# A change to a kernel

A Trainium2 kernel in Tile. Each change is traced through the code before it is run; then its result is given, and at the end why.

## The inputs

From the reference program:

~~~python
D_MODEL = 1024
BATCH = 1
SEQ = 1024
DEPTH = 1
N_META = 16
BLOCK = 128
HEAD_DIM = 64
ROPE_THETA = 10000.0
EPS = 1e-6
NEG_INF = -1e30
SA_HEADS = 8
SA_KV_HEADS = 1
TOPK_MAX = 256
IDX_HEADS = 4
IDX_DIM = 64
SW_HEADS = 8
SW_KV_HEADS = 2
WINDOW = 128
D_FF = 2816
IN_SIZES = (
    SA_HEADS * HEAD_DIM,
    SA_KV_HEADS * HEAD_DIM,
    SA_KV_HEADS * HEAD_DIM,
    IDX_HEADS * IDX_DIM,
    IDX_DIM,
    IDX_HEADS,
    SW_HEADS * HEAD_DIM,
    SW_KV_HEADS * HEAD_DIM,
    SW_KV_HEADS * HEAD_DIM,
    D_MODEL,
    D_MODEL,
)
IN_WIDTH = int(sum(IN_SIZES))
IN_SPLITS = tuple(int(v) for v in np.cumsum(IN_SIZES)[:-1])
kernel_name = "hybrid_dsa_swa_sink_macaron_meta"
_drawn_inputs = setup_inputs
def setup_inputs(seed: int = 0) -> dict:
    key = jax.random.key(seed)
    ks = jax.random.split(key, 20)
    f32 = jnp.float32
    nrm = lambda k, shape, fan_in: jax.random.normal(k, shape, f32) * (fan_in ** -0.5)
    gain = lambda k, shape: 1.0 + 0.01 * jax.random.normal(k, shape, f32)
    L = DEPTH
    return {
        "x": jax.random.normal(ks[0], (BATCH, SEQ, D_MODEL), f32),
        "meta_tokens": jax.random.normal(ks[1], (N_META, D_MODEL), f32),
        "norm_ffn1": gain(ks[2], (L, D_MODEL)),
        "w_ffn1_gate": nrm(ks[3], (L, D_MODEL, D_FF), D_MODEL),
        "w_ffn1_up": nrm(ks[4], (L, D_MODEL, D_FF), D_MODEL),
        "w_ffn1_down": nrm(ks[5], (L, D_FF, D_MODEL), D_FF),
        "norm_mix": gain(ks[6], (L, D_MODEL)),
        "w_in": nrm(ks[7], (L, D_MODEL, IN_WIDTH), D_MODEL),
        "sinks": 0.5 * jax.random.normal(ks[8], (L, SW_HEADS), f32),
        "w_branch_sparse": nrm(ks[9], (L, SA_HEADS * HEAD_DIM, D_MODEL), SA_HEADS * HEAD_DIM),
        "w_branch_swa": nrm(ks[10], (L, SW_HEADS * HEAD_DIM, D_MODEL), SW_HEADS * HEAD_DIM),
        "w_out": nrm(ks[11], (L, D_MODEL, D_MODEL), D_MODEL),
        "norm_ffn2": gain(ks[12], (L, D_MODEL)),
        "w_ffn2_gate": nrm(ks[13], (L, D_MODEL, D_FF), D_MODEL),
        "w_ffn2_up": nrm(ks[14], (L, D_MODEL, D_FF), D_MODEL),
        "w_ffn2_down": nrm(ks[15], (L, D_FF, D_MODEL), D_FF),
        "norm_final": gain(ks[16], (D_MODEL,)),
    }
def setup_inputs(seed=0):
    import zlib
    import numpy as np
    out = dict(_drawn_inputs(seed))
    spreads = {}
    factors = {'norm_ffn1': 8.0, 'norm_mix': 8.0, 'sinks': 8.0, 'norm_ffn2': 8.0, 'norm_final': 5.712}
    for name, (base, spread) in spreads.items():
        noise = np.random.default_rng([zlib.crc32(name.encode()), seed]).standard_normal(out[name].shape)
        drawn = base * np.exp(spread * noise) if base else spread * noise
        out[name] = __import__('jax').numpy.asarray(drawn.astype(out[name].dtype))
    for name, factor in factors.items():
        out[name] = (out[name] * factor).astype(out[name].dtype)
    return out
~~~

## The kernel

This version passes the check below. Parts that the changes do not touch are left out, as marked.

~~~python
import heapq
import re
from contextlib import ExitStack
import numpy as np
import concourse.bass as bass
import concourse.tile as tile
from concourse import mybir
from concourse._compat import with_exitstack
F16 = mybir.dt.float16
F32 = mybir.dt.float32
I32 = mybir.dt.int32
U16 = mybir.dt.uint16
AF = mybir.ActivationFunctionType
ALU = mybir.AluOpType
P = 128
D = 1024
KD = D // P
SEQ = 1024
META = 16
T = META + SEQ
DFF = 2816
NF = DFF // P
# ... lines 23 to 28 left out
EPS = 1e-6
BYTES = {F16: 2, F32: 4, I32: 4, U16: 2}
WS = 256.0
HS = 0.25
HW = (528, 512)
HS0 = (0, 528, 1040)
SUB_ALL = (((0, 272), (272, 528)), ((0, 512),))
SUB_TOK = (((0, 512),), ((0, 512),))
F_GROUPS = ((0, 6), (6, 12), (12, 18), (18, 22))
class View:
    def __init__(self, base, ops, shape, dt):
        self.base, self.ops, self.shape, self.dt = base, ops, tuple(shape), dt
    def _with(self, op, shape, dt=None):
        return View(self.base, self.ops + (op,), shape, dt or self.dt)
    def __getitem__(self, idx):
        ops = self.ops or (("box", idx),)
        shape = np.broadcast_to(np.int8(0), self.shape)[idx].shape
        return View(self.base, ops + (lambda x: x[idx],), shape, self.dt)
    def rearrange(self, pattern, **sizes):
        def groups(text):
            return [(a or b).split() for a, b in re.findall(r"\(([^)]*)\)|(\S+)", text)]
        left, right = (groups(side) for side in pattern.split("->"))
        size = dict(sizes)
        for names, n in zip(left, self.shape):
# ... lines 53 to 55 left out
                    size[a] = n // known
        shape = [int(np.prod([size[a] for a in names])) for names in right]
        return self._with(lambda x: x.rearrange(pattern, **sizes), shape)
    def bitcast(self, dt):
        n = self.shape[-1] * BYTES[self.dt] // BYTES[dt]
        return self._with(lambda x: x.bitcast(dt), self.shape[:-1] + (n,), dt)
# ... lines 62 to 68 stand in the diff
        res = []
        for i, n in zip(idx, self.base.shape):
            if isinstance(i, int):
                res.append((i % n, i % n + 1))
            elif isinstance(i, slice) and (i.step in (None, 1)):
                a, b, _ = i.indices(n)
                res.append((a, b))
            else:
                res.append((0, n))
        return res
    def get(self):
        x = self.base.real()
        for op in self.ops:
            if not isinstance(op, tuple):
                x = op(x)
        return x
class Lazy(View):
    def __init__(self, shape, dt, make, key, bufs, whole):
        View.__init__(self, self, (), shape, dt)
        self.make, self.key, self.bufs, self.whole = make, key, bufs, whole
# ... lines 89 to 95 stand in the diff
        return self.made
TABLES = {AF.Sqrt: 0, AF.Silu: 1, AF.Exp: 2, AF.Tanh: 2, AF.Sign: 2}
def overlap(a, b):
    return a is None or b is None or all(x0 < y1 and y0 < x1 for (x0, x1), (y0, y1) in zip(a, b))
class Engine:
    def __init__(self, plan, name, real):
        self.__dict__.update(plan=plan, name=name, real=real)
    def __getattr__(self, op):
        return lambda *a, **k: self.plan.add(self, op, a, k)
class Plan:
    def __init__(self, nc, tc):
        self.nc, self.tc, self.on = nc, tc, False
        for name, real in (("tensor", "PE"), ("vector", "DVE"), ("scalar", "ACT"), ("gpsimd", "POOL"), ("sync", "SP")):
            setattr(self, name, Engine(self, real, getattr(nc, name)))
        self.items, self.old = [], []
        self.shift = 0
    def tile(self, pool, shape, dt, tag, name, bufs, psum=False):
# ... lines 113 to 118 left out
        shape = (outs or ins)[0].shape
# ... lines 120 to 147 left out
    def add(self, engine, op, args, kw):
        if not self.on:
            give = lambda x: x.get() if isinstance(x, View) else x
            return getattr(engine.real, op)(*[give(a) for a in args], **{k: give(v) for k, v in kw.items()})
        outs = [a for a in args[:1]] + [kw[k] for k in ("out", "accum_out") if k in kw]
        ins = list(args[1:]) + [v for k, v in kw.items() if k not in ("out", "accum_out")]
        outs = [o for o in outs if isinstance(o, View)]
        ins = [o for o in ins if isinstance(o, View)]
        i = len(self.items)
        busy, done = self.cost(engine.name, op, outs, ins)
        if engine.name == "ACT" and "accum_out" in kw:
            busy, done = busy + 0.1, done + 0.19
        deps, new = set(), []
        for views, write in ((ins, False), (outs, True)):
# ... lines 162 to 170 stand in the diff
                    b.first = i
                    if b.made is None:
# ... lines 173 to 180 stand in the diff
    def run(self, keep=(), margin=0.25, early=0.0):
        items, names = self.items, ("PE", "DVE", "ACT", "POOL", "SP")
        count = len(items)
        kept = {id(t.base) for t in keep}
        waits = [0] * count
        users = [[] for _ in range(count)]
        ready = [0.0] * count
        dies = [[] for _ in range(count)]
        queues, free = {}, {}
        tiles = {}
        for i, it in enumerate(items):
            for j in it[6]:
                users[j].append(i)
            waits[i] = len(it[6]) + len(it[7])
            for b in it[7]:
                queues.setdefault(b.key, []).append((i, b))
                free.setdefault(b.key, [-early] * b.bufs)
                tiles[id(b)] = b
        for b in {id(b): b for b in self.old + [t.base for t in keep if t.base.made is not None]}.values():
            if b.key in free and free[b.key]:
# ... lines 201 to 208 stand in the diff
        now = {e: [] for e in names}
        clock = dict.fromkeys(names, 0.0)
        clock["SP"] = -early
        wire = [-early]
        pool_till, table = 0.0, None
        order, when = [], [0.0] * count
        def settle(i):
            e = items[i][0].name
            heapq.heappush(future[e], (ready[i], items[i][8], i))
        def grant(key):
            q, f = queues.get(key, ()), free[key]
# ... lines 220 to 230 left out
        for key in list(queues):
            grant(key)
        while len(order) < count:
            best = None
            for e in names:
                while future[e] and future[e][0][0] <= clock[e]:
                    _, p, i = heapq.heappop(future[e])
# ... lines 238 to 240 left out
                elif future[e]:
                    t = future[e][0][0]
                else:
                    continue
                if best is None or t < best[0]:
                    best = t, e
            t, e = best
# ... lines 248 to 254 stand in the diff
                    busy, done = busy + 1.3, done + 1.3
            clock[e] = t + busy
            end = t + done
            if e == "POOL" and op != "tensor_copy":
                pool_till = end
            if e == "SP":
                size = done - 2.2
                wire[0] = max(wire[0], t + 1.5) + size
                end = wire[0] + 1.2
            when[i] = t
            order.append(i)
            for j in users[i]:
                f = items[j][0].name
                lag = 0.04 if f == e else 0.07 + (margin if f == "PE" else 0.0)
                at = t if f == e == "PE" else end + lag
                ready[j] = max(ready[j], at)
                waits[j] -= 1
# ... lines 272 to 279 stand in the diff
        give = lambda x: x.get() if isinstance(x, View) else x
        with self.tc.manual_schedule(engines=ORDERED):
            for i in order:
# ... lines 283 to 289 stand in the diff
    out = []
    for c0, c1 in subs:
        if (c1 - c0) % P:
            out.append((c0, c0 + META))
            c0 += META
        while c0 < c1:
            out.append((c0, c0 + P))
            c0 += P
    return out
@with_exitstack
def layer_kernel(ctx: ExitStack, tc: tile.TileContext, xT, gains, wgu1, wd1, win, wvi, wbs, wbw, wout,
                 wgu2, wd2, sinks, rope, m_swa0, m_swa, m_sp0, eye, out):
    nc = Plan(tc.nc, tc)
    cst = ctx.enter_context(tc.tile_pool(name="cst", bufs=1))
    big = ctx.enter_context(tc.tile_pool(name="big", bufs=1))
    dram = ctx.enter_context(tc.tile_pool(name="dram", bufs=1, space=bass.MemoryType.DRAM))
    ph = {}
    def new(pool, shape, dt, tag=None, name=None, bufs=1):
        return nc.tile(pool, shape, dt, tag or name, name, bufs, pool is ph.get("ps"))
    def open_phase(name):
        ph["stack"] = ExitStack()
        ph["sb"] = ph["stack"].enter_context(tc.tile_pool(name="sb" + name, bufs=1))
        ph["ps"] = ph["stack"].enter_context(
            tc.tile_pool(name="ps" + name, bufs=1, space=bass.MemoryType.PSUM))
# ... lines 314 to 316 left out
    def hp(shape, dt, name):
        return new(big, shape, dt, tag="hp", name=name, bufs=36)
    def ntmp(name):
        return new(big, [P, 528], F32, tag="nt", name=name, bufs=2)
    def tmp(shape, dt, name):
        return new(big, shape, dt, tag="late", name=name, bufs=8)
    atmp = tmp
    def mcst(shape, dt, name, bufs=1):
        return new(ph["sb"], shape, dt, tag=name, name=name, bufs=bufs)
    def mmps(name):
        return new(ph["ps"], [P, 512], F32, tag="mm", name=name, bufs=3)
    def qkps(name):
        return new(ph["ps"], [P, 512], F32, tag="qk", name=name, bufs=2)
    def trps(name):
        if not ph["mix"]:
            return new(ph["ps"], [P, ph["S"], 512], F32, tag="w", name=name, bufs=8 // ph["S"])[:, 0, :]
        return new(ph["ps"], [P, 512], F32, tag="tr", name=name, bufs=2)
    def small(w, name):
        pool = cst if name.startswith("n_") else ph["sb"]
        return new(pool, [P, w], F32, tag=name, name=name, bufs=2)
    def ptile(name):
# ... lines 338 to 352 stand in the diff
        st = new(big, [P, 1024], F32, tag="wst", name="wst", bufs=2)
        nc.sync.dma_start(st[:, :n], src)
        return st
    def split_w(sp, st, n):
        nc.scalar.activation(sp[:, 0, :n], st[:, :n], AF.Copy, scale=WS)
        nc.vector.scalar_tensor_tensor(sp[:, 1, :n], st[:, :n], WS, sp[:, 0, :n],
                                       op0=ALU.mult, op1=ALU.subtract)
    def wsp_tile():
        return new(big, [P, 2, 1024], F16, tag="wsp", name="wsp", bufs=4)
    def load_w(src, n, st=None):
        if st is None:
            st = load_raw(src, n)
        sp = wsp_tile()
        nc.shift = -300
        split_w(sp, st, n)
        nc.shift = 0
        return sp
    def mm3(ps, w, wcols, xt, xcols, start, stop):
        nc.tensor.matmul(ps, w[:, 0, wcols], xt[:, 0, xcols], start=start, stop=False)
        nc.tensor.matmul(ps, w[:, 0, wcols], xt[:, 1, xcols], start=False, stop=False)
        nc.tensor.matmul(ps, w[:, 1, wcols], xt[:, 0, xcols], start=False, stop=stop)
# ... lines 374 to 377 left out
    def square_into(k, hk, acc):
        w = hk.shape[1]
        if k == 0:
            nc.scalar.activation(acc[:, :w], hk, AF.Square)
        else:
            sq = ntmp("sq")
            nc.scalar.activation(sq[:, :w], hk, AF.Square)
            nc.vector.tensor_add(acc[:, :w], acc[:, :w], sq[:, :w])
    def new_acc():
        return new(big, [P, 528], F32, tag="acc", name="acc", bufs=2)
    def norm_stats(acc, subs):
        bl = blocks_of(subs)
        nb = len(bl)
        ps = trps("nsum")
        for j, (b0, _) in enumerate(bl):
            nc.tensor.matmul(ps[:, j:j + 1], acc[:, b0:b0 + P], ones, start=True, stop=True)
        a = small(8, "n_a")
        nc.vector.tensor_scalar(a[:, :nb], ps[:, :nb], 1.0 / D, EPS, op0=ALU.mult, op1=ALU.add)
        r = small(8, "n_r")
# ... lines 397 to 407 stand in the diff
        for s0, s1 in subs:
            ps = trps("nbc")
            for j, (b0, b1) in enumerate(bl):
                if s0 <= b0 < s1:
                    nc.tensor.matmul(ps[:, b0 - s0:b1 - s0], r[:, j:j + 1].to_broadcast([P, P]),
                                     ident[:, :b1 - b0], start=True, stop=True)
            res.append((s0, s1, ps))
        return res
    def fpage(shape, dt, name):
        return new(ph["sb"], shape, dt, tag="fp", name=name, bufs=19)
    def ftmp(name):
        return new(ph["sb"], [P, 528], F32, tag="ft", name=name, bufs=6)
    def fbtmp(name):
        return new(ph["sb"], [P, 528], F32, tag="fb", name=name, bufs=5)
    def wide(name):
        return new(ph["ps"], [P, ph["S"], 512], F32, tag="w", name=name, bufs=8 // ph["S"])
    def norm_u(r, hs, gi, subs, keep=False, saved=None):
        width = hs[0].shape[1]
        u = [hp([P, 2, width], F16, "u") for _ in range(KD)]
        rb = hp([P, width], F32, "rb") if keep else None
        for s0, s1, ps in norm_bcast(r, subs):
            w = s1 - s0
            for k in (range(KD) if saved is None else (0, 4, 1, 5, 2, 6, 3, 7)):
                if saved is not None and k % 4 < 2:
                    t = saved[k] = ftmp("un")
                else:
                    t = ntmp("un")
                nc.vector.scalar_tensor_tensor(t[:, :w], hs[k][:, s0:s1], g_all[:, gi, k:k + 1], ps[:, :w],
                                               op0=ALU.mult, op1=ALU.mult)
                nc.scalar.activation(u[k][:, 0, s0:s1], t[:, :w], AF.Copy)
                nc.vector.tensor_sub(u[k][:, 1, s0:s1], t[:, :w], u[k][:, 0, s0:s1])
            if keep:
                nc.scalar.activation(rb[:, s0:s1], ps[:, :w], AF.Copy)
        return (u, rb) if keep else u
    def ffn(u, rb, hs, gi, wgu, wd, other_half, passes, saved, before_passes):
        S = ph["S"]
        wa = hs[0][0].shape[1] // S
        wb = 512 // S
        va = lambda t: t[:, :S * wa].rearrange("p (s w) -> p s w", s=S)
        vb = lambda t: t[:, :512].rearrange("p (s w) -> p s w", s=S)
        def split_x(dst, src):
            nc.scalar.activation(dst[:, 0, :], src, AF.Copy)
            nc.vector.tensor_sub(dst[:, 1, :], src, dst[:, 0, :])
# ... lines 451 to 460 left out
        made = [0]
# ... lines 462 to 466 left out
            for s, c0, c1 in halves_of(x):
                proj(ps[:, s, :c1 - c0], w, tiles, c0, c1)
        def pview(ps, x):
            return ps[:, :, :wa] if x == 0 else ps[:, 0:1, :512]
        def tview(t, x):
# ... lines 472 to 478 stand in the diff
                    weights[0] = wide_weights(*jobs[0][1:3])
                    fetch(1)
                    t_blocks.extend(make_t())
                for i in range(2):
                    pg = wide("pg")
                    plain(pg, ws[2 * i], u[x], x)
                    s = fbtmp("silu")
                    nc.scalar.activation(tview(s, x), pview(pg, x), AF.Silu, scale=1.0 / WS)
                    if (x, i) == (0, 1):
                        other_half()
                    pu = wide("pu")
                    plain(pu, ws[2 * i + 1], u[x], x)
                    nc.vector.scalar_tensor_tensor(tview(s, x), pview(pu, x), HS / WS, tview(s, x),
                                                   op0=ALU.mult, op1=ALU.mult)
                    vals[2 * i + x] = s
            return vals
# ... lines 495 to 500 left out
        WT = (512, S * wa, 512, S * wa)
        def make_t():
# ... lines 503 to 512 left out
            for i in range(4):
                (a1, a2), (b1, b2) = firsts[i], (saved.get(k) or gained(ftmp("tu"), 1, k) for k in (i, i + 4))
                if a1 is None:
                    a1, a2 = [gained(hp([P, 528], F32, "tu"), 0, k) for k in (i, i + 4)]
                tiles = a1, b1, a2, b2
                for lst, t, n in zip(res, combine(*tiles, ftmp("t1")), WT):
                    dst = fpage([P, 2, n], F16, "tb")
# ... lines 520 to 531 left out
        def sums(s1, s2, s3, s4, a11, a12, a21, a22):
            nc.vector.tensor_add(s1, a21, a22)
            nc.vector.tensor_sub(s2, s1, a11)
            nc.vector.tensor_sub(s3, a11, a21)
            nc.vector.tensor_sub(s4, a12, s2)
        def parts_of(x1, x2, x3, x4, n):
            return (x1, 0), (x1, n), (x2, 0), (x2, n), (x3, 0), (x3, n), (x4, 0)
        def high(sp, st, n):
            nc.scalar.activation(sp[:, 0, :n], st[:, :n], AF.Copy, scale=WS)
        def low(sp, st, n):
            nc.vector.scalar_tensor_tensor(sp[:, 1, :n], st[:, :n], WS, sp[:, 0, :n],
                                           op0=ALU.mult, op1=ALU.subtract)
        def sum_tiles():
            return [new(ph["sb"], [P, 1024], F32, tag="wS", name=n_, bufs=2) for n_ in ("sa", "sb")]
        def late_tiles():
            return (new(ph["sb"], [P, 2, 1024], F16, tag="ws", name="x3", bufs=2),
                    new(ph["sb"], [P, 2, 512], F16, tag="w4", name="x4", bufs=2))
# ... lines 549 to 562 left out
        weights, fetched = {}, {}
        def fetch(i):
            if i < len(jobs):
                n = 2 * jobs[i][3]
                fetched[i] = [load_raw(src, n) for src in jobs[i][1:3]]
        def prepare(i):
# ... lines 569 to 571 left out
            lo, hi, both = slice(0, n), slice(n, 2 * n), 2 * n
            r1, r2 = fetched.pop(i)
            x1, x2 = wsp_tile(), wsp_tile()
            sa, sb = sum_tiles()
            x3, x4 = late_tiles()
# ... lines 577 to 595 left out
        def pump(t):
            while todo and t > 0:
                cost, step = todo.pop(0)
                step()
                t -= cost
        def drain():
            pump(1e9)
        def fast(weights, blocks, order):
            a11, a12, s2, s3, s1, s4, a22 = weights
            b11, b21, b22, t1, t2, t3, t4 = blocks
# ... lines 606 to 612 stand in the diff
                bank, w, tiles, stride, n, start = what[name]
                if bank not in banks:
                    banks[bank] = wide(bank)
                ps = banks[bank]
                product(ps, *w, tiles, stride, n, start, True)
                pump(share)
                yield name, ps[:, :, :n]
            drain()
        UP = ("p1", "p6", "p7", "p5", "c11", "p74", "p53")
        DOWN = ("p1", "p7", "p5", "p6", "c11", "p74", "p53")
        turn = [0]
        def joint(blocks, order):
            i = turn[0]
            turn[0] += 1
            own = prepare(i + 1)
            todo.extend(own[:7] + tail[:4] + own[7:10] + tail[4:] + own[10:])
            tail.clear()
            return fast(weights.pop(i), blocks, order)
        def half_products(m, blocks, first, done):
            make = fbtmp if m else ftmp
            for what, ps in joint(blocks, UP):
                if what == "p1":
                    base = fbtmp("base")
# ... lines 636 to 640 left out
                elif what == "p7":
                    c22 = make("c22")
                    nc.vector.tensor_add(vb(c22), ps, va(base)[:, :, :wb])
                elif what == "p5":
                    nc.vector.tensor_add(vb(c22), ps, vb(c22))
                    done(3, c22, vb(c22))
                elif what == "p74":
                    c21 = make("c21")
                    nc.vector.tensor_add(va(c21), ps, va(base))
                    done(2, c21, va(c21))
                else:
# ... lines 652 to 657 stand in the diff
                t = ftmp("g11")
                nc.scalar.activation(va(t), ps, AF.Silu, scale=1.0 / WS)
                gates[0] = (t, va(t))
            def done(i, t, v):
                if i == 1:
                    c = ftmp("g12")
                    nc.scalar.activation(vb(c), v, AF.Silu, scale=1.0 / WS)
                    gates[1] = (c, vb(c))
                else:
                    nc.scalar.activation(v, v, AF.Silu, scale=1.0 / WS)
                    gates[i] = (t, v)
            half_products(0, blocks, first, done)
            return gates
        def up_part(blocks, gates):
            def done(i, v):
                g = gates[i][1]
                nc.vector.scalar_tensor_tensor(g, v, HS / WS, g, op0=ALU.mult, op1=ALU.mult)
            half_products(1, blocks, lambda ps: done(0, ps), lambda i, t, v: done(i, v))
            return [g[0] for g in gates]
        def add_down(d, x, ps, w, src=None):
# ... lines 678 to 680 left out
        def fast_down(d, blocks):
            for what, ps in joint(blocks, DOWN):
                if what == "p1":
                    base = fbtmp("base")
# ... lines 685 to 696 left out
        jobs = []
        for f0, f1 in F_GROUPS:
            for f in range(f0, f1, 2):
                if f:
                    jobs.append(("u", wgu[2 * f + 1], wgu[2 * f + 3], 512))
                if f == f1 - 2 and f1 < NF or f0 < f < f1 - 2 or f == f0 < f1 - 2:
                    jobs.append(("g", wgu[2 * f + 4], wgu[2 * f + 6], 512))
            n = (f1 - f0) // 2 * P
            if f1 < NF:
                for d in range(0, KD, 2):
                    o = 2 * f0 * P
                    jobs.append(("d", wd[d // 2][:, o:o + 2 * n], wd[d // 2][:, o + 2 * n:o + 4 * n], n))
        def split_later(lst, t, x, when=None):
            dst = new_hid(x)
            lst.append(dst)
            n = dst.shape[2]
# ... lines 713 to 719 stand in the diff
                last = f1 == NF
                made[0] = 0
                hid = []
                down = [[] for _ in range(7)]
                for f in range(f0, f1, 2):
                    if f:
                        vals = up_part(blocks, gates)
                    for i, c in enumerate((vals[0], vals[2], vals[3])):
                        split_later(down[i], c, i // 2)
                    if last:
                        extra = []
                        split_later(extra, vals[1], 1)
                        hid += [[down[0][-1], extra[0]], [down[1][-1], down[2][-1]]]
                        if f == NF - 2:
                            drain()
                    else:
                        spare = (ftmp if f == 0 else fbtmp)("t1")
                        quads = vals
                        todo.append((0, lambda: combine(*quads, spare)))
# ... lines 739 to 745 stand in the diff
        before_passes()
        ready = None
        for x, subs, done in passes:
            c0, c1 = subs[0][0], subs[-1][1]
            full = c1 - c0 == hs[x][0].shape[1]
            acc = new_acc()
            for d in range(KD):
                nd = (f1 - f0) * P
                w = load_w(wd[d // 2][:, 2 * f0 * P + d % 2 * nd:2 * f0 * P + (d % 2 + 1) * nd], nd)
                if ph["mix"]:
# ... lines 756 to 773 left out
                else:
                    pv, hv = ps[:, 0, :c1 - c0], hs[x][d][:, c0:c1]
                    proj(pv, w, [t[x] for t in hid], c0, c1)
                nc.vector.scalar_tensor_tensor(hv, pv, DS, hv, op0=ALU.mult, op1=ALU.add)
                square_into(d, hs[x][d][:, c0:c1], acc[:, c0:])
                if d == 0:
                    warm = small(1, "n_warm")
                    nc.scalar.activation(warm, acc[:, c0:c0 + 1], AF.Sqrt)
                if ready and d == 0:
                    r = norm_stats(*ready[:2])
                if ready and d == 1:
# ... lines 785 to 808 stand in the diff
        u2.append(norm_u(r, h[x], 1, SUB_ALL[x]))
        for k in range(KD):
            nc.sync.dma_start(hsp[k][:, HS0[x]:HS0[x + 1]], h[x][k])
    def to_mix():
# ... lines 813 to 820 stand in the diff
            t = hp([P, HW[x]], F32, "cs")
            nc.sync.dma_start(t, rope[i][:, HS0[x]:HS0[x + 1]])
            lst.append(t)
    msk0 = mcst([P, META + P], F32, "msk0")
    nc.sync.dma_start(msk0, m_swa0)
# ... lines 826 to 830 left out
    nc.sync.dma_start(snk, sinks.to_broadcast([P, 8]))
    snk8 = mcst([P, 8], F32, "snk8")
    nc.vector.tensor_scalar(snk8, snk, 8.0, None, op0=ALU.mult)
    def rope_split(w1, w2, x, subs):
        ys = [tmp([P, 2, 528], F16, "ry") for _ in range(2)]
        o = subs[0][0]
        for c0, c1 in subs:
            w = c1 - c0
            p1 = mmps("rp1")
# ... lines 840 to 842 left out
            for y, a, b, op in ((ys[0], p1, p2, ALU.subtract), (ys[1], p2, p1, ALU.add)):
                t1 = tmp([P, 528], F32, "rt1")
# ... lines 845 to 853 left out
        for half in range(2):
# ... lines 855 to 860 left out
        for half in range(2):
# ... lines 862 to 868 left out
        c0 = META if x == 0 else 0
# ... lines 870 to 920 left out
        step = -(-w // (n * 16)) * 16
# ... lines 922 to 937 left out
        for c0, c1 in pieces(w):
# ... lines 939 to 984 left out
        key = st("key")
        nc.vector.tensor_scalar(key, d, 1, 31, op0=ALU.bitwise_xor, op1=ALU.logical_shift_left)
# ... lines 987 to 1003 left out
        half = key.bitcast(U16).rearrange("p (n t) -> p n t", t=2)
        low, carry = st("low", F32), st("car", F32)
        nc.vector.tensor_tensor(out=low, in0=half[:, :, 0], in1=cnt, op=ALU.add)
        nc.vector.tensor_scalar(carry, low, 65536.0, None, op0=ALU.is_ge)
# ... lines 1008 to 1037 left out
    def mm_pv(ps, pt, po, v, start, stop=False):
# ... lines 1039 to 1044 left out
        of = o.rearrange("p h d -> p (h d)")
        ps = trps("otr")
# ... lines 1047 to 1055 left out
        c0 = 0 if b == 0 else META + P * (b - 1)
        c1 = META + P * (b + 1)
# ... lines 1058 to 1084 left out
        first = True
# ... lines 1086 to 1145 left out
        c0 = META if x == 0 else 0
# ... lines 1147 to 1149 left out
        pb = mmps("p_br")
# ... lines 1151 to 1166 left out
        first = 4 * x
        scores((first, first + 1))
        half = q_groups((x,), 4, 1)
# ... lines 1170 to 1192 left out
        gt, pb = gated(x, gw, bw, oT_s[x])
# ... lines 1194 to 1201 left out
        c0 = META if x == 0 else HS0[1]
# ... lines 1203 to 1212 left out
    def ffn2_norm(x, acc):
        u, rb = norm_u(norm_stats(acc, SUB_TOK[x]), h2[x], 2, SUB_TOK[x], keep=True, saved=saved2 if x else None)
        u3.append(u)
        rb3.append(rb)
    h2, u3, rb3, saved2 = [[]], [], [], {}
    mT0 = []
    acc = new_acc()
# ... lines 1220 to 1243 left out
    select(6, kth[6])
    sparse_block(6, qa, oT_s[1])
    for d in range(6, 8):
        sparse_merge(0, d, mT0)
    project_out(0, 0, 4, mT0, acc)
# ... lines 1249 to 1255 stand in the diff
            ffn2_norm(0, acc)
# ... lines 1257 to 1266 stand in the diff
        for k in range(KD):
            t = ftmp("yo")
            nc.vector.scalar_tensor_tensor(t[:, :w], h2[x][k][:, c0:c1], g_all[:, 3, k:k + 1], ps[:, :w],
                                           op0=ALU.mult, op1=ALU.mult)
            nc.sync.dma_start(out[k * P:(k + 1) * P, 512 * x + c0:512 * x + c1], t[:, :w])
# ... lines 1272 to 1280 stand in the diff
    def chunks(w):
        kin, n = w.shape
        return np.ascontiguousarray(w.reshape(kin // P, P, n // P, P).transpose(2, 1, 0, 3)).reshape(
            n // P, P, kin)
    xT = np.concatenate([a["meta_tokens"], a["x"][0]], axis=0).T
    r = {"xT": np.ascontiguousarray(xT).reshape(KD, P, T)}
    g = np.stack([a["norm_ffn1"][0], a["norm_mix"][0], a["norm_ffn2"][0], a["norm_final"]])
    r["gains"] = np.ascontiguousarray(g.reshape(4, KD, P).transpose(2, 0, 1))
    def gu(n):
        s = np.stack([chunks(a[f"w_ffn{n}_gate"][0]), chunks(a[f"w_ffn{n}_up"][0])], axis=1)
        return np.ascontiguousarray(s.reshape(2 * NF, P, D))
    def down(n):
        c = chunks(a[f"w_ffn{n}_down"][0])
        c = c.reshape(KD // 2, 2, P, NF, P)
        parts = []
# ... lines 1296 to 1299 left out
        return np.ascontiguousarray(np.concatenate(parts, axis=2)).reshape(KD // 2, P, 2 * DFF)
# ... lines 1301 to 1304 left out
    qa, ka, va, qi, ki, wi, qs, ks, vs, ga, gb = [w[:, off[i]:off[i + 1]] for i in range(11)]
# ... lines 1306 to 1336 left out
def kernel(**inputs):
# ... lines 1338 to 1342 left out
    for name in _ORDER:
        arr = np.ascontiguousarray(r[name])
        arrays[f"in_{name}_dram"] = arr
        args.append(nc.dram_tensor(f"in_{name}_dram", arr.shape, mybir.dt.from_np(arr.dtype),
                                   kind="ExternalInput").ap())
    args.append(nc.dram_tensor("out_0_dram", (D, SEQ), F32, kind="ExternalOutput").ap())
# ... lines 1349 to 1353 left out
~~~

## The check

Each version is built for the chip and then run in the instruction-level simulator with its race detector on. The run must end, and the outputs must be finite and agree with the reference within bounds. A version can fail by a data race, a semaphore race, a deadlock, NaN or inf, wrong values, a read of memory that it has not written, or a refusal by the build. The simulator fills memory that was never written with NaN and refuses most reads of bytes that still belong to an earlier tile. Tile gives a tile its slot at its first write; tiles of one tag take their slots in the order in which the code first writes them, while other ready work may be reordered; a deadlock over slots is found when the kernel is built.

## Change 1, to the kernel above

~~~diff
--- before.py
+++ after.py
@@ -62,7 +62,7 @@
     def to_broadcast(self, shape):
         return self._with(lambda x: x.to_broadcast(shape), shape)
     def box(self):
-        if self.base.whole or not self.ops or not isinstance(self.ops[0], tuple):
+        if not self.ops or not isinstance(self.ops[0], tuple):
             return None
         idx = self.ops[0][1]
         idx = [i for i in (idx if isinstance(idx, tuple) else (idx,)) if i is not None]
@@ -89,7 +89,8 @@
         self.made = None
         self.live = False
         self.seen = []
-        self.last = self.first = None
+        self.first = None
+        self.uses, self.till = [], 0.0
     def real(self):
         if self.made is None:
             self.made = self.make()
@@ -162,9 +163,10 @@
             for v in views:
                 b, box = v.base, v.box()
                 for j, other, wrote in b.seen:
-                    if (write or wrote) and j != i and overlap(box, other):
+                    if (write or wrote) and j != i and (overlap(box, other) or b.whole and not (
+                            engine.name == "PE" == self.items[j][0].name)):
                         deps.add(j)
-                if write and box is None:
+                if write and (box is None or b.whole and engine.name != "PE"):
                     b.seen = []
                 b.seen.append((i, box, write))
                 if b.first is None:
@@ -173,8 +175,9 @@
                         new.append(b)
                     else:
                         self.old.append(b)
-                b.last = i
-        shared = sum(v.dt == F32 and not v.base.whole for v in ins) > 1 and not any(v.base.whole for v in ins)
+                if b.uses[-1:] != [i]:
+                    b.uses.append(i)
+        shared = sum(v.shape[1:] != (1,) for v in ins) > 1 and not any(v.base.whole for v in ins)
         self.items.append((engine, op, args, kw, busy, done, deps, new, i + self.shift, shared))
     def start(self):
         self.on = True
@@ -201,8 +204,10 @@
                 free[b.key].pop()
             tiles[id(b)] = b
         for b in tiles.values():
-            if id(b) not in kept and b.last is not None:
-                dies[b.last].append(b)
+            if id(b) not in kept:
+                b.left = len(b.uses)
+                for i in b.uses:
+                    dies[i].append(b)
         for q in queues.values():
             q.reverse()
         future = {e: [] for e in names}
@@ -248,7 +253,7 @@
             i = heapq.heappop(now[e])[1] if now[e] else heapq.heappop(future[e])[2]
             engine, op, args, kw, busy, done, deps, new, _, shared = items[i]
             if e == "DVE" and shared and pool_till > t:
-                busy, done = busy + 0.4, done + 0.4
+                busy, done = busy + 0.5, done + 0.5
             elif e == "ACT" and len(args) > 2 and args[2] in TABLES:
                 if TABLES[args[2]] != table:
                     table = TABLES[args[2]]
@@ -272,8 +277,9 @@
                 if not waits[j]:
                     settle(j)
             for b in dies[i]:
-                if b.key in free:
-                    free[b.key].append(end + 0.1)
+                b.left, b.till = b.left - 1, max(b.till, end + 0.1)
+                if b.key in free and not b.left:
+                    free[b.key].append(b.till)
                     grant(b.key)
         self.on = False
         self.log = [(when[i], items[i]) for i in order]
@@ -283,7 +289,7 @@
                 engine, op, args, kw = items[i][:4]
                 getattr(engine.real, op)(*[give(a) for a in args], **{k: give(v) for k, v in kw.items()})
         for b in tiles.values():
-            b.seen, b.first, b.last = [], None, None
+            b.seen, b.first, b.uses, b.till = [], None, [], 0.0
         self.items, self.old = [], []
         return max(clock.values())
 def blocks_of(subs):
@@ -338,15 +344,15 @@
         return new(ph["sb"], [P, T], F32, tag="P", name=name, bufs=3)
     open_phase("ffn1")
     ph["S"] = 2
+    nc.start()
     h = [[hp([P, HW[x]], F32, "h") for _ in range(KD)] for x in range(2)]
-    def load_h(x):
-        for k in range(KD):
-            nc.sync.dma_start(h[x][k], xT[k][:, HS0[x]:HS0[x + 1]])
-    load_h(0)
+    CUT = 272
+    for k in range(KD):
+        nc.sync.dma_start(h[0][k][:, :CUT], xT[k][:, :CUT])
+    g_all = new(cst, [P, 4, KD], F32, name="g_all")
+    nc.sync.dma_start(g_all, gains)
     ident = new(cst, [P, P], F32, name="ident")
     nc.sync.dma_start(ident, eye)
-    g_all = new(cst, [P, 4, KD], F32, name="g_all")
-    nc.sync.dma_start(g_all, gains)
     ones = new(cst, [P, 1], F32, name="ones")
     nc.vector.memset(ones, 1.0)
     def load_raw(src, n):
@@ -397,11 +403,12 @@
         nc.scalar.activation(r[:, :nb], a[:, :nb], AF.Sqrt)
         nc.vector.reciprocal(r[:, :nb], r[:, :nb])
         e = small(8, "n_e")
-        nc.vector.tensor_mul(e[:, :nb], r[:, :nb], r[:, :nb])
-        nc.vector.tensor_mul(e[:, :nb], e[:, :nb], a[:, :nb])
-        nc.vector.tensor_scalar(e[:, :nb], e[:, :nb], -0.5, 1.5, op0=ALU.mult, op1=ALU.add)
-        nc.vector.tensor_mul(r[:, :nb], r[:, :nb], e[:, :nb])
+        newton(r[:, :nb], e[:, :nb], a[:, :nb])
         return r
+    def newton(r, e, a):
+        nc.vector.scalar_tensor_tensor(e, r, -0.5, r, op0=ALU.mult, op1=ALU.mult)
+        nc.vector.tensor_mul(e, e, a)
+        nc.vector.scalar_tensor_tensor(r, e, 1.5, r, op0=ALU.add, op1=ALU.mult)
     def norm_bcast(r, subs):
         bl = blocks_of(subs)
         res = []
@@ -472,7 +479,7 @@
             return va(t) if x == 0 else t[:, None, :512]
         t_blocks = []
         def plain_pair(f):
-            ws = [load_w(wgu[2 * f + i], 1024, raws.pop(0) if raws else None) for i in range(4)]
+            ws = [pre.pop(0) if pre else load_w(wgu[2 * f + i], 1024) for i in range(4)]
             vals = [None] * 4
             for x in range(2):
                 if x == 1:
@@ -606,7 +613,7 @@
             what = {"p1": ("pa", a11, b11, wa, wa, True), "p6": ("pb", s2, t2, wa, wa, True),
                     "p7": ("pc", s3, t3, wb, wb, True), "p5": ("pd", s1, t1, wb, wb, True),
                     "c11": ("pa", a12, b21, wa, wa, False), "p74": ("pc", a22, t4, wa, wa, False),
-                    "p53": ("pd", s4, b22, wb, wb, False)}
+                    "p53": ("pd", s4, b22, wb, wb, False), "p3": ("pb", s4, b22, wb, wb, True)}
             banks = {}
             share = sum(c for c, _ in todo) / len(order)
             for name in order:
@@ -652,6 +659,37 @@
                     c12 = va(base)[:, :, :wb]
                     nc.vector.tensor_add(c12, ps, c12)
                     done(1, base, c12)
+        def urgent(steps):
+            for step in steps:
+                nc.shift = -200
+                yield step
+                nc.shift = 0
+        def first_products(m, blocks, first, done):
+            for what, ps in urgent(joint(blocks, FIRST)):
+                if what == "p1":
+                    base = fbtmp("base")
+                    nc.scalar.activation(va(base), ps, AF.Copy)
+                elif what == "p3":
+                    c12 = ftmp("c12")
+                    nc.scalar.activation(vb(c12), ps, AF.Copy)
+                elif what == "c11":
+                    first(ps)
+                elif what == "p7":
+                    c22 = ftmp("c22")
+                    nc.vector.tensor_add(vb(c22), ps, va(base)[:, :, :wb])
+                elif what == "p5":
+                    nc.vector.tensor_add(vb(c22), ps, vb(c22))
+                    nc.vector.tensor_add(vb(c12), ps, vb(c12))
+                elif what == "p6":
+                    nc.vector.tensor_add(vb(c22), ps[:, :, :wb], vb(c22))
+                    done(3, c22, vb(c22))
+                    nc.vector.tensor_add(va(base), ps, va(base))
+                    nc.vector.tensor_add(vb(c12), va(base)[:, :, :wb], vb(c12))
+                    done(1, c12, vb(c12))
+                else:
+                    c21 = ftmp("c21")
+                    nc.vector.tensor_add(va(c21), ps, va(base))
+                    done(2, c21, va(c21))
         def gate_part(blocks):
             gates = [None] * 4
             def first(ps):
@@ -713,7 +751,133 @@
             when = todo if when is None else when
             when.append((0, lambda: nc.scalar.activation(dst[:, 0, :], t[:, :n], AF.Copy)))
             when.append((0.7, lambda: nc.vector.tensor_sub(dst[:, 1, :], t[:, :n], dst[:, 0, :])))
-        vals = plain_pair(0)
+        def first_pair():
+            sl = ((0, 0, 272), (0, 272, 528), (1, 0, 512))
+            width = [c1 - c0 for _, c0, c1 in sl]
+            acc = [new_acc(), new_acc()]
+            u = [[hp([P, 2, HW[x]], F16, "u") for _ in range(KD)] for x in range(2)]
+            un = [[hp([P, 528], F32, "tu") if k < 4 else tmp([P, 528], F32, "tu") for k in range(KD)], []]
+            vals = [None] * 4
+            sp = [wsp_tile() for _ in range(4)]
+            r_, a_, rb, sums_ = {}, {}, {}, {}
+            def squares(s):
+                x, c0, c1 = sl[s]
+                for k in range(KD):
+                    t = (acc[x][:, c0:c1] if k == 0 else (ntmp if k % 2 else fbtmp)("sq")[:, :width[s]])
+                    nc.scalar.activation(t, hs[x][k][:, c0:c1], AF.Square)
+                    if k:
+                        nc.vector.tensor_add(acc[x][:, c0:c1], acc[x][:, c0:c1], t)
+            def nblocks(s):
+                x, c0, c1 = sl[s]
+                return blocks_of(((c0, c1),))
+            def norm(s):
+                x, c0, c1 = sl[s]
+                ps = wide("nsb")
+                bl = nblocks(s)
+                n = len(bl)
+                for j, (b0, _) in enumerate(bl):
+                    nc.tensor.matmul(ps[:, 0, j:j + 1], acc[x][:, b0:b0 + P], ones, start=True, stop=True)
+                a, r, e = (small(8, t)[:, :n] for t in ("n_a", "n_r", "n_e"))
+                nc.vector.tensor_scalar(a, ps[:, 0, :n], 1.0 / D, EPS, op0=ALU.mult, op1=ALU.add)
+                nc.scalar.activation(r, a, AF.Sqrt)
+                nc.vector.reciprocal(r, r)
+                newton(r, e, a)
+                for j, (b0, b1) in enumerate(bl):
+                    nc.tensor.matmul(ps[:, 1, b0 - c0:b1 - c0], r[:, j:j + 1].to_broadcast([P, P]),
+                                     ident[:, :b1 - b0], start=True, stop=True)
+                rb[s] = ps[:, 1, :c1 - c0]
+            def norm_part(s, k):
+                x, c0, c1 = sl[s]
+                if x and len(un[1]) <= k:
+                    raise IndexError(k)
+                t = un[x][k][:, c0:c1]
+                nc.vector.scalar_tensor_tensor(t, hs[x][k][:, c0:c1], g_all[:, gi, k:k + 1], rb[s],
+                                               op0=ALU.mult, op1=ALU.mult)
+                nc.scalar.activation(u[x][k][:, 0, c0:c1], t, AF.Copy)
+                nc.vector.tensor_sub(u[x][k][:, 1, c0:c1], t, u[x][k][:, 0, c0:c1])
+            def weight(i):
+                split_w(sp[i], raws[i], 1024)
+            def matmuls(s, order):
+                x, c0, c1 = sl[s]
+                ps = [wide("pw") for _ in range(2)]
+                for k in order:
+                    for i in range(4):
+                        mm3(ps[i // 2][:, i % 2, :width[s]], sp[i], slice(k * P, (k + 1) * P), u[x][k],
+                            slice(c0, c1), k == order[0], k == order[-1])
+                for i in range(2):
+                    j = 2 * i + x
+                    if vals[j] is None:
+                        vals[j] = fbtmp("silu")
+                    v = vals[j][:, c0:c1]
+                    nc.scalar.activation(v, ps[i][:, 0, :width[s]], AF.Silu, scale=1.0 / WS)
+                    nc.vector.scalar_tensor_tensor(v, ps[i][:, 1, :width[s]], HS / WS, v, op0=ALU.mult, op1=ALU.mult)
+            squares(0)
+            norm(0)
+            weight(0)
+            for k in range(KD):
+                norm_part(0, k)
+                if k in (1, 3, 5):
+                    weight((k + 1) // 2)
+                if k == 4:
+                    squares(1)
+            norm(1)
+            matmuls(0, tuple(range(KD)))
+            for k in range(KD):
+                norm_part(1, k)
+                if k == 2:
+                    squares(2)
+            norm(2)
+            matmuls(1, tuple(range(KD)))
+            order = (0, 4, 1, 5, 2, 6, 3, 7)
+            un[1] = [tmp([P, 528], F32, "tu") if k < 4 else ftmp("tu") for k in range(KD)]
+            for k in order:
+                norm_part(2, k)
+            matmuls(2, order)
+            r1, r2 = load_raw(jobs[0][1], 1024), load_raw(jobs[0][2], 1024)
+            x1a, x1b = (fpage([P, 2, 512], F16, "x1") for _ in range(2))
+            x2 = wsp_tile()
+            sa, sb = sum_tiles()
+            x3, x4 = late_tiles()
+            lo, hi = slice(0, 512), slice(512, 1024)
+            weights[0] = ((x1a, 0), (x1b, 0)) + parts_of(x2, x2, x3, x4, 512)[2:]
+            for x1, half in ((x1a, lo), (x1b, hi)):
+                high(x1, r1[:, half], 512), low(x1, r1[:, half], 512)
+            sums(sb[:, lo], sa[:, lo], sa[:, hi], sb[:, hi], r1[:, lo], r1[:, hi], r2[:, lo], r2[:, hi])
+            for dst, t, n in ((x3, sb, 1024), (x2, sa, 1024), (x4, r2[:, hi], 512)):
+                high(dst, t, n), low(dst, t, n)
+            tb = [[None] * 4 for _ in range(4)]
+            for i in range(4):
+                t1 = ftmp("t1")
+                a1, b1, a2, b2 = un[0][i], un[1][i], un[0][i + 4], un[1][i + 4]
+                nc.vector.tensor_sub(vb(t1), vb(b1), va(a1)[:, :, :wb])
+                nc.vector.tensor_sub(vb(b1), vb(b2), vb(b1))
+                nc.vector.tensor_sub(va(a1)[:, :, :wb], vb(b2), vb(t1))
+                nc.vector.tensor_sub(va(a2), va(a2), va(a1))
+                for j, t in enumerate((t1, a1, b1, a2)):
+                    tb[j][i] = fpage([P, 2, WT[j]], F16, "tb")
+                for j, t in ((0, t1), (2, b1), (1, a1), (3, a2)):
+                    split_x(tb[j][i], t[:, :WT[j]])
+            fetch(1)
+            return vals, u, tb
+        def first_gate(blocks):
+            gates = [None] * 4
+            def first(ps):
+                t = ftmp("g11")
+                nc.scalar.activation(va(t), ps, AF.Silu, scale=1.0 / WS)
+                gates[0] = (t, va(t))
+            def done(i, t, v):
+                nc.scalar.activation(v, v, AF.Silu, scale=1.0 / WS)
+                gates[i] = (t, v)
+            first_products(0, blocks, first, done)
+            return gates
+        FIRST = ("p1", "p3", "c11", "p7", "p5", "p6", "p74")
+        parts = [gate_part]
+        if u is None:
+            vals, u, t_blocks = first_pair()
+            parts = [first_gate]
+        else:
+            vals = plain_pair(0)
+            parts = [first_gate]
         blocks = (u[0][:4], u[0][4:], u[1][4:]) + tuple(t_blocks)
         with tc.manual_schedule(engines=ORDERED):
             for f0, f1 in F_GROUPS:
@@ -739,7 +903,11 @@
                         for i, t in ((0, spare), (2, vals[1]), (1, vals[0]), (3, vals[2])):
                             split_later(down[3 + i], t, i % 2 ^ 1, tail)
                     if f < NF - 2:
-                        gates = gate_part(blocks)
+                        gates = (parts.pop() if parts else gate_part)(blocks)
+                        if nc.on:
+                            nc.run(keep=hs[0] + hs[1] + u[0] + u[1][4:] + sum(t_blocks, []) + [ident, ones, g_all]
+                                   + [t for t, _ in gates] + [t for t, _ in weights[1]] + fetched[2]
+                                   + sum(down, []))
                 if not last:
                     for d in range(0, KD, 2):
                         fast_down(d, down)
@@ -785,24 +953,15 @@
                     ready[2](r)
             ready = acc, subs, done
         return acc
-    u1, rb1 = [], []
-    def ffn1_norm(x):
-        acc = new_acc() if x == 0 else acc_b
-        for k in range(KD if x == 0 else 0):
-            square_into(k, h[x][k], acc)
-        u, rb = norm_u(norm_stats(acc, SUB_ALL[x]), h[x], 0, SUB_ALL[x], keep=True, saved=saved1 if x else None)
-        u1.append(u)
-        rb1.append(rb)
-    saved1 = {}
-    raws = [load_raw(wgu1[i], 1024) for i in range(2)]
-    load_h(1)
-    ffn1_norm(0)
-    acc_b = new_acc()
+    raws = [load_raw(wgu1[0], 1024)]
     for k in range(KD):
-        sq = acc_b if k == 0 else ftmp("sq")
-        nc.gpsimd.tensor_mul(sq[:, :512], h[1][k], h[1][k])
-        if k:
-            nc.gpsimd.tensor_add(acc_b[:, :512], acc_b[:, :512], sq[:, :512])
+        nc.sync.dma_start(h[0][k][:, CUT:], xT[k][:, CUT:HS0[1]])
+    raws.append(load_raw(wgu1[1], 1024))
+    for i in (2, 3):
+        raws.append(new(ph["sb"], [P, 1024], F32, tag="wS", name="wst", bufs=2))
+        nc.sync.dma_start(raws[i], wgu1[i])
+    for k in range(KD):
+        nc.sync.dma_start(h[1][k], xT[k][:, HS0[1]:])
     u2 = []
     hsp = new(dram, [KD, P, T], F32, name="hspill")
     def mix_norm(x, r):
@@ -813,8 +972,8 @@
         close_phase()
         open_phase("mix")
         nc.start()
-    acc = ffn(u1, rb1, h, 0, wgu1, wd1, lambda: ffn1_norm(1),
-              ((0, SUB_ALL[0], lambda r: mix_norm(0, r)), (1, SUB_ALL[1], None)), saved1, to_mix)
+    acc = ffn(None, None, h, 0, wgu1, wd1, None,
+              ((0, SUB_ALL[0], lambda r: mix_norm(0, r)), (1, SUB_ALL[1], None)), None, to_mix)
     cos, sin = [], []
     for lst, i in ((cos, 0), (sin, 1)):
         for x in range(2):
@@ -1249,7 +1408,7 @@
     select(7, kth[7])
     sparse_block(7, qa, oT_s[1])
     project_out(0, 4, 8, mT0, acc)
-    mT1 = []
+    mT1, pre = [], []
     for d in range(KD):
         sparse_merge(1, d, mT1)
         if d == 3:
@@ -1257,10 +1416,12 @@
     h2.append([])
     acc = new_acc()
     project_out(1, 0, 8, mT1, acc)
-    nc.run(early=6.0, keep=h2[0] + h2[1] + u3[0] + rb3 + [acc])
+    pre += [load_w(wgu2[i], 1024) for i in range(2)]
+    nc.run(early=6.0, keep=pre + h2[0] + h2[1] + u3[0] + rb3 + [acc])
     close_phase()
     open_phase("ffn2")
     ph["S"] = 1
+    nc.start()
     def write_out(x, c0, c1, r):
         (s0, s1, ps), = norm_bcast(r, ((c0, c1),))
         w = c1 - c0
@@ -1272,9 +1433,10 @@
     def last_pass(x, c0, c1):
         return x, ((c0, c1),), lambda r: write_out(x, c0, c1, r)
     passes = [last_pass(0, 0, 512), last_pass(1, 0, 512)]
-    acc = ffn(u3, rb3, h2, 2, wgu2, wd2, lambda: ffn2_norm(1, acc), passes, saved2, lambda: None)
+    acc = ffn(u3, rb3, h2, 2, wgu2, wd2, lambda: ffn2_norm(1, acc), passes, saved2, nc.start)
     x, subs, done = passes[-1]
     done(norm_stats(acc, subs))
+    nc.run(early=6.0)
     close_phase()
 def _layout(inputs):
     a = {k: np.ascontiguousarray(v) for k, v in inputs.items()}
~~~

### Trace

1. Hunks in order.
- `box()` now also gives boxes for PSUM tiles. `uses`, `left` and `till` replace `last`.
- `add` orders PE against PE on a PSUM tile by box, and every other pair by the whole tile. The `shared` test changes cost only.
- `run` frees a planned slot once every user has been scheduled.
- `h`, `g_all`, `ident` and `ones` are loaded inside a plan, with `h[0]` cut at column 272.
- `newton` replaces four DVE ops.
- `plain_pair` takes weights from `pre`. `what` gains `p3` in bank tile `pb`.
- New: `urgent`, `first_products`, `first_pair`, `first_gate`, and a `nc.run(keep=...)` after the first gate.
- The old ffn1 norm, including its GpSimd squares, is removed. `raws` becomes two `wst` and two `wS` tiles.
- ffn2 is planned in two runs, with two weights preloaded.

2. Does the removed norm leave a reader behind? `u1`, `rb1`, `saved1` and `acc_b` fed only `ffn`, which now gets `None`. `u is None` selects `first_pair`, which returns `u` and `t_blocks`, so `make_t` is not called in ffn1. `weights[0]` and `fetch(1)` are produced in `first_pair`. `pre` is bound in the outer function before ffn2 calls `plain_pair`.

3. Newton: e = (r·−0.5)·r, then e·a, then r = (e+1.5)·r. This equals r(1.5 − 0.5·a·r²), the removed formula.

4. Norm by slices. For (0,272), 272 % 128 = 16, so the blocks are (0,16), (16,144), (144,272). The sum for the first block reads `acc[:, 0:128]`, which `squares(0)` has written. The broadcast uses only `ident[:, :16]`, so the extra rows are harmless. The slice (272,528) gives 272..400 and 400..528; the last slice gives four blocks. Sums go to `ps[:, 0]` and the broadcast to `ps[:, 1]`: with S=2 these are different 2 KiB banks, so `start=True` in one does not clear the other.

5. Slots in `first_pair`.
- `hp`: 16 h + 16 u + 4 `tu` = 36 of 36.
- `late`: 4 from `un[0]` + 4 from `un[1]` = 8 of 8.
- `fb`: squares are transient; four `silu`, then `base` makes 5 of 5.
- `ft`: four `tu`, then `t1` one per trip; `un[1][4]` has its last read in trip 0. Later `spare`, `c12`, `g11`, `c22`, `c21` make five of six.
- `fp`: two `x1` + 16 `tb` = 18 of 19. A hidden tile placed there can wait for `x1a` (last read p1) or `x1b` (last read c11); neither product needs a hidden tile. `new_hid` is left out.
- `wsp`: four `sp`; `x2` is fifth and waits for `matmuls(2)`, written earlier.
- `wS`: `raws[2]`, `raws[3]` are read by `weight(2)`, `weight(3)` before `sums` writes `sa`, `sb`.
No tile here waits on a reader that itself needs that tile.

6. Weight blocks. `sums(sb lo, sa lo, sa hi, sb hi, ...)` gives s1, s2, s3, s4. `x2` splits `sa`, so offsets 0 and 512 are s2 and s3; `x3` splits `sb`, giving s1 and s4; `x4` is a22. `fast` unpacks `a11, a12, s2, s3, s1, s4, a22`, which matches `parts_of`.

7. Activation blocks: t1 = b12−b11; b1 becomes t3 = b22−b12; a1 becomes t2 = b22−t1 on 256 columns of each half, while the other 8 keep b11, as for zero padding; a2 becomes t4 = b21−t2. The widths 512, 528, 512, 528 agree with `WT`.

8. The products: p1 `pa`, p3 `pb`, c11 `pa`, p7 `pc`, p5 `pd`, p6 `pb`, p74 `pc`.
- c22 = p7+p1, then +p5, then +p6.
- c12 = p3, then +p5, then +(p1+p6).
- c21 = p74+(p1+p6), where p74 accumulates on p7. c11 accumulates p2 onto p1.
These are the sums that the `UP` schedule forms. Could p6 overwrite p3 while ACT copies it? The pair is ACT against PE, so `b.whole and not (... PE ...)` adds the dependency. p6 has `start=True`, so its 264 columns do not inherit p3's bits. `pd` holds only p5; nothing adds p3 a second time.

9. Reuse of `base`: c11 follows the ACT copy through the same rule. `first_gate` stores c12 in its own `ft` tile, so `base` dies after c21. `up_part` reads the stored views with matching widths.

10. Is anything needed after the mid-ffn run missing from `keep`? Later `blocks` need `u[0]`, `u[1][4:]` and the t blocks: listed. `u[1][:4]` is read only by the first pair. h, gates, `weights[1]`, `fetched[2]` and `down` are listed. `vals` are read by steps in `todo` and `tail`, which `joint` queues and `fast` drains before the run. The step filling `fetched[2]` is left out. This run opens `manual_schedule` inside another; that handling is not printed.

11. PE against PE by box: can reordering harm? In `matmuls`, `i=0` and `i=1` write different banks and have separate accumulation groups, so swapping them keeps the sums. Only the first write carries the tile in `new`; the `i=1` matmul may therefore be planned before the slot is granted. On the machine it waits for the older tile's evacuation. For mm1 that evacuation reads mm0, whose matmuls precede it, and needs no mm1 result, so no cycle appears. Broadcast matmuls sharing one bank each start and stop alone; the Trainium skill's PSUM page says `first_mm` clears bits, not data, so earlier columns survive.

12. The same relaxation reaches the mix phase. There `mm_pv(..., start, stop=False)` could depend on the first start in a shared bank preceding other column ranges. Those bodies are left out. Ready matmuls are popped in code order, `i + self.shift`, which limits swaps without excluding them.

13. ffn2: `pre` holds two of four `wsp` slots and is kept over the run; `plain_pair` loads the other two. h2, u3[0], rb3 and acc are kept as before. The second plan starts in `before_passes`, and the final `nc.run` emits the last write-out before `close_phase`.

14. Weighing: formulas, widths, slot counts and keep lists all close. The riskiest new access is p6 writing `pb` after p3, closed by the whole-tile dependency between ACT and PE. What remains open is PE reordering within a bank in unprinted mix code and the nested schedule. The forecast is a pass, with wrong values or a slot deadlock as the alternatives.

Verdict before the run: it passes the check (chance of passing: 66 in 100).

### Result

The version deadlocked.

~~~text
DeadlockException: Deadlock detected!
Tile wsp_8556 (needed by I-8557, InstActivation from kernel.py::290) is waiting for a slot of tag 'wsp' (without tag= or offset=, a tile's tag is its name) of pool 'big' (bufs=4); all of that tag's slots are held by wsp_8274, wsp_8302, wsp_8408, wsp_8470.
Tile ps_s_8512 (needed by I-8513, InstMatmult from kernel.py::290) is waiting for a slot of tag 'qk' of pool 'psmix' (bufs=2); all of that tag's slots are held by ps_s_8500, ps_s_8504.
Tile wst_8576 (needed by I-8577, InstDMACopy from kernel.py::290) is waiting for a slot of tag 'wst' (without tag= or offset=, a tile's tag is its name) of pool 'big' (bufs=2); all of that tag's slots are held by wst_8436, wst_8506.
If the tiles on a line above must be live at the same time, raise bufs= for their tag or give some of them another tag.
  line 1511, in kernel: with tile.TileContext(nc) as tc:
~~~

## Trying a fix

The message: activation I-8557 lacks a `wsp` slot, matmul I-8513 lacks a `qk` slot for `ps_s_8512` (held by `ps_s_8500`, `ps_s_8504`), and DMA I-8577's `wst_8576` lacks a `wst` slot (held by `wst_8436`, `wst_8506`). `run` attaches the slot grant only to a tile's first item, through `new`. Change 1's `box()` and PE exemption in `add` removed the edge from that item to matmuls on other columns. Such a matmul can be emitted before the grant, ahead of the older tiles' readers. PE then likely stops at I-8513, those readers stand behind I-8557, and its slot needs later PE work; the score code is left out. Step 11 saw the early matmul but dismissed a cycle. A repair can put every user after the slot grant. Doing so in `add` also covers boxed SBUF tiles and keeps the relaxation.

~~~diff
--- before.py
+++ after.py
@@ -170,4 +170,6 @@
                     b.seen = []
                 b.seen.append((i, box, write))
+                if b.made is None and b.first not in (None, i):
+                    deps.add(b.first)
                 if b.first is None:
                     b.first = i
~~~

Every planned use of an unmade tile now follows the item that waits for its slot, and that slot is freed only after all older users are emitted. The emitted order is therefore free of slot cycles. The new edges all point backwards in code and add no tile, so the planner should not stall. What stays open is a fault the deadlock hid: reordered accumulation ranges in left-out mix code, or the ffn2 plans. A pass is more likely than not. Chance of passing: 77 in 100.

The patched version passed the check.

The pass with only these lines added bears out the missing order; which pairs closed the cycle was a guess at left-out lines, and the patched version was not run on a chip. It cures the fault for the check. It gives up planned overlap between an SBUF tile's first item and its other users, and in PSUM the freedom to plan another matmul ahead of the first one, although only the grant must precede them. Restoring the None box for PSUM tiles would also mend the PSUM case, but would drop the relaxation.

## Why change 1 failed

The planner's own code gives the rule: `waits[i] = len(it[6]) + len(it[7])` counts the slot grant for a tile's first item alone, and `get` makes the tile at whichever of its items is emitted first. Every other item of the tile must therefore come after that grant, and here only an edge from the first item, direct or through other items, can ensure it. Before the change the None box of PSUM tiles made each later matmul into a tile depend on an earlier one.

On a chip. The build stops while the instructions are being ordered, so no program exists and nothing reaches a chip.

The trace in hindsight. Step 11 found the mechanism: "the `i=1` matmul may therefore be planned before the slot is granted". It then closed it with "no cycle appears" after looking at one PSUM tag and its evacuations alone. But `manual_schedule` holds PE to the plan's order, so a PE instruction issued ahead of its grant also holds back later PE reads of other tags, on which ACT and then the evacuations can depend.

Step 12 rightly says that code order does not exclude swaps, but `i + self.shift` ranks only instructions whose `waits` reached zero. A first write without its grant is not in the heap, so its sibling can pass it. The `waits` line beside the `b.first = i` branch showed this before the run.

Step 14 therefore should not have counted the slots as closed: step 5 counts only tags used in `first_pair`, and the deadlock is in the mix phase. Its "riskiest new access", the p6 write to `pb`, is not where the fault lay, and the patched version passes with the order of the products as written.

To carry over. When a planner's dependencies are narrowed from whole tiles to boxes, check that every access of a tile still comes after the tile's slot grant, whether through an edge from the access that waits for it or otherwise. If one can come before it, follow what the blocked engine holds back on the other engines and tags before calling the wait harmless.
